# A change to a kernel

A Trainium2 kernel in Tile. Each change is traced through the code before it is run; then its result is given, and at the end why.

## The inputs

From the reference program:

~~~python
D_MODEL = 2048
BATCH = 1
SEQ = 256
DEPTH = 1
CONV_CH = 1024
CONV_KERNEL = 31
N_HEADS = 8
HEAD_DIM = 128
ATTN_WIDTH = N_HEADS * HEAD_DIM
ROT_DIM = HEAD_DIM // 4
ROPE_THETA = 500000.0
MOBA_BLOCK = 256
MOBA_TOPK = 3
Q_CHUNK = 64
N_BRANCH = 2
D_FF = 5632
FFN_CONV = 3
LN_EPS = 1e-5
DEEPNORM_ALPHA = (2.0 * DEPTH) ** 0.25
DEEPNORM_BETA = (8.0 * DEPTH) ** -0.25
IN_SPLITS = [2 * CONV_CH,
             2 * CONV_CH + ATTN_WIDTH,
             2 * CONV_CH + 2 * ATTN_WIDTH,
             2 * CONV_CH + 3 * ATTN_WIDTH]
IN_COLS = 2 * CONV_CH + 3 * ATTN_WIDTH + N_BRANCH * D_MODEL
kernel_name = "hybrid_conformer_moba_convffn_deepnorm_adaln"
_first_inputs = setup_inputs
_narrow_inputs = setup_inputs
~~~

The reference program's inputs, by name, type and shape:

~~~text
x: float32 [1, 256, 2048]
c: float32 [1, 2048]
w_ada: float32 [1, 2048, 12288]
b_ada: float32 [1, 12288]
w_in: float32 [1, 2048, 9216]
conv_dw_w: float32 [1, 31, 1024]
conv_dw_b: float32 [1, 1024]
conv_ln_g: float32 [1, 1024]
conv_ln_b: float32 [1, 1024]
w_conv_out: float32 [1, 1024, 2048]
b_conv_out: float32 [1, 2048]
w_attn_out: float32 [1, 1024, 2048]
w_out: float32 [1, 2048, 2048]
ln1_g: float32 [1, 2048]
ln1_b: float32 [1, 2048]
w_up: float32 [1, 2048, 11264]
ffn_dw_w: float32 [1, 3, 5632]
ffn_dw_b: float32 [1, 5632]
w_down: float32 [1, 5632, 2048]
ln2_g: float32 [1, 2048]
ln2_b: float32 [1, 2048]
~~~

## The kernel

This version passes the check below.

~~~python
from collections import deque
from contextlib import ExitStack
import concourse.bass as bass
import concourse.tile as tile
from concourse import mybir
from concourse._compat import with_exitstack
F32 = mybir.dt.float32
F32R = mybir.dt.float32r
AF = mybir.ActivationFunctionType
OP = mybir.AluOpType
AX = mybir.AxisListType
PSUM = bass.MemoryType.PSUM
D = 2048
S = 256
KT = D // 128
CC = 1024
CT = CC // 128
CK = 31
H = 8
HD = 128
ROT = 32
FF = 5632
FT = FF // 128
EPS = 1e-5
ALPHA = 2.0 ** 0.25
QSCALE = HD ** -0.5
NEG = -1e30
@with_exitstack
def layer_kernel(ctx: ExitStack, tc: tile.TileContext, x, c, w_ada, b_ada, w_in, conv_dw_w, conv_dw_b,
                 conv_ln_g, conv_ln_b, w_conv_out, b_conv_out, w_attn_out, w_out, ln1_g, ln1_b,
                 w_up, ffn_dw_w, ffn_dw_b, w_down, ln2_g, ln2_b, k_ident, k_mask, k_rope, out):
    nc = tc.nc
    x = x[0]
    w_ada, b_ada, w_in, w_conv_out, w_attn_out, w_out, w_up, w_down = (
        t[0] for t in (w_ada, b_ada, w_in, w_conv_out, w_attn_out, w_out, w_up, w_down))
    conv_dw_w, ffn_dw_w = conv_dw_w[0], ffn_dw_w[0]
    ln2_g, ln2_b = ln2_g[0], ln2_b[0]
    cst = ctx.enter_context(tc.tile_pool(name="cst", bufs=1))
    big = ctx.enter_context(tc.tile_pool(name="big", bufs=1))
    st = ctx.enter_context(tc.tile_pool(name="st", bufs=5))
    wk = ctx.enter_context(tc.tile_pool(name="wk", bufs=2))
    ps = ctx.enter_context(tc.tile_pool(name="ps", bufs=2, space=PSUM))
    def pst(name, tag="m"):
        return ps.tile([128, 512], F32, tag=tag, name=name, bufs=6 if tag == "a" else 2)
    def slot(i, shape, dt, name):
        return big.tile(shape, dt, tag=f"h{i}", name=name)
    def traced():
        return nc.cur_bb.bb.instructions
    def order(a, b):
        tc.add_manual_dep(b, a.name, mybir.DependencyInfo(mybir.DependencyClass.NoSync, mybir.DependencyReason.DATA),
                          reason="issue order")
    lazy = set()
    def idle(op):
        lazy.add(op.ins.name)
    def keep_order(start, engines=(mybir.EngineType.DVE, mybir.EngineType.Activation)):
        last = {}
        for ins in list(traced())[start:]:
            if ins.engine in engines:
                if ins.engine in last:
                    order(last[ins.engine], ins)
                last[ins.engine] = ins
        return last
    def wide(i, dt, name):
        return [slot(i + j, [128, 8, 256], dt, f"{name}{j}") for j in range(2)]
    ident = cst.tile([128, 128], F32, name="ident")
    rows = slot(13, [128, 6, 128], F32, "rows")
    nc.scalar.dma_start(rows[0:16, 0], c.rearrange("o (r p) -> (o r) p", p=128))
    nc.scalar.dma_start(ident, k_ident)
    nc.scalar.dma_start(rows[0:96, 1], b_ada.rearrange("(r p) -> r p", p=128))
    xr = [slot(i, [128, D], F32, f"xr{i}") for i in (11, 16)]
    def load_x(a, b):
        prev = [i for i in traced() if i.engine == mybir.EngineType.SP][-1]
        for t in range(2):
            op = nc.sync.dma_start(xr[t][:, a * 128:b * 128], x[t * 128:(t + 1) * 128, a * 128:b * 128])
            order(prev, op.ins)
    def columns(name, i, n):
        p = pst(name + "_ps")
        nc.tensor.transpose(p[:, :n], rows[:n, i], ident[:n, :n])
        t = cst.tile([128, n], F32, name=name)
        return t, p[:, :n]
    def vec(ap):
        return ap.rearrange("o (r p) -> (o r) p", p=128)
    ccol, p = columns("ccol", 0, 16)
    nc.scalar.activation(ccol, p, AF.Silu)
    bada, p = columns("bada", 1, 96)
    nc.scalar.copy(bada, p)
    ones = cst.tile([128, 128], F32, name="ones")
    nc.gpsimd.memset(ones, 1.0)
    mask = cst.tile([128, 256], F32, name="mask")
    ropec = cst.tile([128, 256], F32, name="ropec")
    ropes = cst.tile([128, 256], F32, name="ropes")
    rows2 = wk.tile([44, 128], F32, name="rows2", bufs=1)
    def load_vectors():
        prev = [i for i in traced() if i.engine == mybir.EngineType.SP][-1]
        def put(dst, src):
            nc.gpsimd.dma_start(dst, src)
        r0 = 0
        for ap, n in ((conv_dw_b, 8), (conv_ln_g, 8), (conv_ln_b, 8), (b_conv_out, 16), (ln1_g, 16), (ln1_b, 16),
                      (ffn_dw_b, 44)):
            put(rows[r0:r0 + n, 2], vec(ap))
            r0 += n
        cwr = conv_dw_w.rearrange("k (r p) -> (k r) p", p=128)
        fwr = ffn_dw_w.rearrange("k (r p) -> (k r) p", p=128)
        put(rows[:, 3], cwr[:128])
        put(rows[:120, 4], cwr[128:])
        put(rows[:88, 5], fwr[:88])
        put(rows2, fwr[88:])
        put(mask, k_mask)
        put(ropec, k_rope[0])
        put(ropes, k_rope[1])
    xT = wide(0, F32, "xT")
    def turn_x(a, b, late=False):
        for k in range(a, b, 2):
            p = pst("px", "m")
            for j in range(2):
                for t in range(2):
                    op = nc.tensor.transpose(p[:, j * 256 + t * 128:j * 256 + t * 128 + 128],
                                             xr[t][:, (k + j) * 128:(k + j + 1) * 128], ident)
                    if late:
                        idle(op)
            nc.scalar.copy(xT[k // 8][:, k % 8:k % 8 + 2], p.rearrange("p (a b) -> p a b", a=2))
    def cwcol(k, t):
        i = k * CT + t
        return cw[i // 128][:, i % 128:i % 128 + 1]
    def fwcol(k, t):
        i = k * FT + t
        return fw[i // 88][:, i % 88:i % 88 + 1]
    mod = cst.tile([128, 96], F32, name="mod")
    ada_done = [0]
    pieces, spare, EA = [0], [0], 1
    LZ = 99
    later = []
    quiet = [False]
    cap = [9]
    def ada(cols, done, n=None):
        n = n or 1024 // len(cols)
        piece = pieces[0]
        pieces[0] += 1
        w = n * len(cols)
        m = 1024 // w
        acc_all = wk.tile([128, 1024], F32, tag="acc", name="acc", bufs=2)
        acc = acc_all[:, :w]
        row = cols[0] >= 5 * D
        if row:
            nc.gpsimd.memset(acc, 0.0)
            nc.gpsimd.dma_start(acc[0:1], b_ada[cols[0]:cols[0] + n].rearrange("(o n) -> o n", o=1))
        for k0 in range(0, KT, m):
            if piece < EA:
                raw = slot((8, 9, 10, 12, 14, 15)[spare[0] % 6], [128, 1024], F32, "araw")
                spare[0] += 1
            else:
                raw = st.tile([128, 1024], F32, tag="raw", name="araw")
            for j in range(m):
                src = w_ada[(k0 + j) * 128:(k0 + j + 1) * 128]
                if len(cols) == 2:
                    src = src[:, cols[0]:cols[0] + 4096].rearrange("p (a b) -> p a b", a=2)[:, :, :n]
                    nc.sync.dma_start(raw[:, j * w:(j + 1) * w].rearrange("p (a b) -> p a b", a=2), src)
                else:
                    nc.sync.dma_start(raw[:, j * w:(j + 1) * w], src[:, cols[0]:cols[0] + n])
            for j in range(m):
                k = k0 + j
                r = raw[:, j * w:(j + 1) * w]
                if not cols[0]:
                    h = acc_all[:, (k % 2) * 512:(k % 2) * 512 + 512]
                    if k < 2:
                        nc.vector.tensor_scalar(h, r, ccol[:, k:k + 1], None, OP.mult)
                    else:
                        nc.vector.scalar_tensor_tensor(h, r, ccol[:, k:k + 1], h, OP.mult, OP.add)
                    if k == KT - 1:
                        nc.vector.tensor_tensor(acc, acc, h, OP.add)
                elif k == 0 and not row:
                    nc.scalar.activation(acc, r, AF.Copy, scale=ccol[:, 0:1])
                else:
                    op = nc.vector.scalar_tensor_tensor(acc, r, ccol[:, k:k + 1], acc, OP.mult, OP.add)
                    if ada_done[0] >= LZ:
                        idle(op)
            yield 1.15 if k0 else 0.1
        later.append([3, lambda: done(acc, cols, n)])
        ada_done[0] += 1
        yield 0.3
    def to_columns(acc, cols, n, quick=False):
        w = n * len(cols)
        red = wk.tile([128, 8], F32, tag="red", name="red")
        junk = wk.tile([128, 128], F32, tag="junk", name="junk", bufs=1)
        for b in range(w // 512):
            p = pst("pa")
            for i in range(4):
                j = b * 4 + i
                nc.tensor.transpose(p[:, i * 128:(i + 1) * 128], acc[:, j * 128:(j + 1) * 128], ident)
            if quick:
                nc.vector.tensor_reduce(red[:, b * 4:b * 4 + 4], p.rearrange("p (a b) -> p a b", a=4), AX.X, OP.add)
            else:
                for i in range(4):
                    j = b * 4 + i
                    nc.scalar.activation(junk, p[:, i * 128:(i + 1) * 128], AF.Copy, accum_out=red[:, j:j + 1])
        m = n // 128
        for i, c0 in enumerate(cols):
            a = c0 // 128
            if (a // 16) % 3 == 0:
                nc.vector.tensor_tensor(mod[:, a:a + m], red[:, i * m:(i + 1) * m], bada[:, a:a + m], OP.add)
            else:
                nc.vector.scalar_tensor_tensor(mod[:, a:a + m], red[:, i * m:(i + 1) * m], 1.0, bada[:, a:a + m],
                                               OP.add, OP.add)
    uh, ul = wide(2, F32R, "uh"), wide(4, F32R, "ul")
    def split(hi, lo, src, tmp=None):
        nc.scalar.copy(hi, src)
        nc.vector.tensor_tensor(lo, src, hi.bitcast(F32), OP.subtract)
    def make_u(acc, cols, n):
        start = len(traced())
        to_columns(acc, cols, n, True)
        if not cols[0]:
            ready.append(chunk(in_src(0)[:128], 1024, True))
        for k in range(cols[0] // 128, cols[0] // 128 + n // 128):
            h, j = divmod(k, 8)
            t = wk.tile([128, 256], F32, tag="t", bufs=4, name="u")
            sc, sh = mod[:, 16 + k:17 + k], mod[:, k:k + 1]
            nc.scalar.activation(t, xT[h][:, j], AF.Identity, bias=sh, scale=sc)
            split(uh[h][:, j], ul[h][:, j], t)
        if not cols[0]:
            for ins in keep_order(start).values():
                head.enter_context(tc.issue_after(ins))
    ready, head = [], ExitStack()
    gate2 = []
    ada_q = deque()
    bg_q = deque()
    att_q = deque()
    for i in range(2):
        ada_q.append(ada([i * 256, D + i * 256], make_u, 256))
    for i in range(1, 4):
        ada_q.append(ada([i * 512, D + i * 512], make_u))
    g1 = cst.tile([128, 16], F32, name="g1")
    def make_g1(acc, cols, n):
        to_columns(acc, cols, n)
        a = cols[0] // 128
        nc.vector.tensor_scalar(g1[:, a - 32:a - 24], mod[:, a:a + 8], 1.0 / ALPHA, None, OP.mult)
    for i in range(2):
        ada_q.append(ada([2 * D + i * 1024], make_g1))
    u2h, u2l, after_ln1 = [], [], []
    def make_u2(acc, cols, n):
        to_columns(acc, cols, n)
        k0 = (cols[0] - 3 * D) // 128
        u2_cols(k0)
        after_ln1.append(k0)
        if normed[0] > k0:
            u2_tiles(k0, min(4, normed[0] - k0))
    x1 = []
    def x1_tokens():
        x1.extend(slot((8, 10)[t], [128, D], F32, f"x1_{t}") for t in range(2))
        for k in range(0, KT, 2):
            for j in range(2):
                h, i = divmod(k + j, 8)
                idle(nc.scalar.activation(xT[h][:, i], xT[h][:, i], AF.Identity, bias=l1b[:, k + j:k + j + 1],
                                     scale=l1g[:, k + j:k + j + 1]))
            yield 0.3
        yield 1.0
        for k in range(0, KT, 2):
            p = pst("px1")
            for t in range(2):
                for j in range(2):
                    nc.tensor.transpose(p[:, t * 256 + j * 128:t * 256 + j * 128 + 128],
                                        xT[(k + j) // 8][:, (k + j) % 8, t * 128:(t + 1) * 128], ident)
            for t in range(2):
                nc.scalar.copy(x1[t][:, k * 128:k * 128 + 256], p[:, t * 256:t * 256 + 256])
            yield 0.5
    normed = [0]
    us = cst.tile([128, 16], F32, name="us")
    ub = cst.tile([128, 16], F32, name="ub")
    def u2_cols(k0):
        ks = slice(k0, k0 + 4)
        t2, s2 = mod[:, 48 + k0:52 + k0], mod[:, 64 + k0:68 + k0]
        nc.vector.tensor_tensor(us[:, ks], l1g[:, ks], s2, OP.mult)
        nc.vector.tensor_tensor(ub[:, ks], l1b[:, ks], s2, OP.mult)
        nc.vector.tensor_tensor(ub[:, ks], ub[:, ks], t2, OP.add)
    def u2_tiles(k0, n=4):
        for k in range(k0, k0 + n):
            h, j = divmod(k, 8)
            t = wk.tile([128, 256], F32, tag="t", bufs=4, name="u2")
            if k < 2:
                nc.scalar.activation(u2h[h][:, j], xT[h][:, j], AF.Identity, bias=ub[:, k:k + 1], scale=us[:, k:k + 1])
                nc.scalar.activation(t, xT[h][:, j], AF.Identity, bias=ub[:, k:k + 1], scale=us[:, k:k + 1])
                nc.vector.tensor_tensor(u2l[h][:, j], t, u2h[h][:, j].bitcast(F32), OP.subtract)
                continue
            nc.scalar.activation(t, xT[h][:, j], AF.Identity, bias=ub[:, k:k + 1], scale=us[:, k:k + 1])
            split(u2h[h][:, j], u2l[h][:, j], t)
        if k0 + n == KT:
            bg_q.append(x1_tokens())
    for i in range(4):
        ada_q.append(ada([3 * D + i * 512, 4 * D + i * 512], make_u2))
    for i in range(2):
        ada_q.append(ada([5 * D + i * 1024], lambda acc, cols, n: gate2.append(acc)))
    def drain(q):
        while q:
            for _ in q[0]:
                pass
            q.popleft()
    def ada_until(n):
        while ada_done[0] < n:
            if next(ada_q[0], None) is None:
                ada_q.popleft()
        finish(ada_done[0] - n)
    def finish(keep=0):
        while len(later) > keep:
            later.pop(0)[1]()
    def tick():
        for e in later:
            e[0] -= 1
        while later and later[0][0] <= 0:
            later.pop(0)[1]()
    class Rate:
        def __init__(self):
            self.left = 0.0
        def step(self, q, amount):
            self.left += amount
            while q and self.left > 0:
                r = next(q[0], None)
                if r is None:
                    q.popleft()
                else:
                    self.left -= r
            if not q:
                self.left = 0.0
    rates = {"ada": 0.0, "bg": 0.0, "att": 0.7}
    r_ada, r_bg, r_att = Rate(), Rate(), Rate()
    def chunk(src, width, two=False):
        n = src.shape[0] // 128
        raw = st.tile([128, 1024], F32, tag="raw", name="wraw")[:, :n * width]
        if n > 1:
            nc.sync.dma_start(raw.rearrange("p (j c) -> p j c", j=n), src.rearrange("(j p) c -> p j c", j=n))
        elif two:
            nc.sync.dma_start(raw.rearrange("p (a b) -> p a b", a=2), src)
        else:
            nc.sync.dma_start(raw, src)
        if not quiet[0]:
            tick()
        wh = st.tile([128, 1024], F32R, tag="wh", name="wh", bufs=3)[:, :n * width]
        wl = st.tile([128, 1024], F32R, tag="wl", name="wl", bufs=3)[:, :n * width]
        nc.scalar.copy(wh, raw)
        nc.vector.tensor_tensor(wl, raw, wh.bitcast(F32), OP.subtract)
        if ada_done[0] < cap[0] and not quiet[0]:
            r_ada.step(ada_q, rates["ada"])
        r_att.step(att_q, rates["att"])
        r_bg.step(bg_q, rates["bg"])
        return wh, wl
    def feat(banks, part, wh, wl, ah, al, first, last):
        for i in range(len(banks) * part, len(banks) * (part + 1)):
            o = banks[i // 2][:, (i % 2) * 256:(i % 2) * 256 + 256]
            cs = slice(i * 128, (i + 1) * 128)
            nc.tensor.matmul(o, wh[:, cs], ah, start=first and i % 2 == 0, stop=False, skip_group_check=True)
            nc.tensor.matmul(o, wh[:, cs], al, start=False, stop=False, skip_group_check=True)
            nc.tensor.matmul(o, wl[:, cs], ah, start=False, stop=last, skip_group_check=True)
    def toks(banks, part, wh, wl, ah, al, first, last):
        ts = slice(part * 128, (part + 1) * 128)
        m, width = len(banks) // 2, wh.shape[1]
        for n in range(m):
            cs = slice(n * 512, min((n + 1) * 512, width))
            o = banks[part * m + n][:, :cs.stop - cs.start]
            nc.tensor.matmul(o, ah[:, ts], wh[:, cs], start=first, stop=False)
            nc.tensor.matmul(o, al[:, ts], wh[:, cs], start=False, stop=False)
            nc.tensor.matmul(o, ah[:, ts], wl[:, cs], start=False, stop=last)
    def group(rows, src, ah, al, fn, two=False, tags="aaaa", need=None, ready=(), hold=0, width=None):
        banks = [pst(f"acc{i}{t}", t) for i, t in enumerate(tags)]
        held, width = [], width or 256 * len(tags)
        ready, n = list(ready), 1024 // width
        for k in range(rows[0], rows[-1] + 1, n):
            for j in range(k, k + n):
                if need:
                    need(j)
            w = ready.pop(0) if ready else chunk(src[k * 128:(k + n) * 128], width, two)
            for j in range(n):
                cs = slice(j * width, (j + 1) * width)
                held.append((w[0][:, cs], w[1][:, cs], ah(k + j), al(k + j), k + j == rows[0],
                             k + j == rows[-1]))
            if k == rows[0] and len(rows) > 1 or rows[-1] - hold < k + n - 1 < rows[-1]:
                continue
            start = len(traced())
            for part in range(2):
                for h in held:
                    fn(banks, part, *h)
            if hold and k + n > rows[-1]:
                keep_order(start, (mybir.EngineType.PE,))
            held = []
        return banks
    lin = slot(6, [128, 8, 256], F32, "lin")
    gat = slot(7, [128, 8, 256], F32, "gat")
    qk = [slot(8, [128, 8, 256], F32, "q"), slot(9, [128, 8, 256], F32, "k")]
    v = slot(10, [128, 2, 1024], F32, "v")
    hcs = []
    gates = [None, None]
    def flat(t):
        return t.rearrange("p a b -> p (a b)")
    def in_src(g):
        if g < 2:
            return w_in[:, :2 * CC].rearrange("k (a b) -> k a b", a=2)[:, :, g * 512:(g + 1) * 512]
        return w_in[:, g * 1024:(g + 1) * 1024]
    def store(g):
        if g < 2:
            return [flat(lin)[:, g * 1024:g * 1024 + 512], flat(lin)[:, g * 1024 + 512:g * 1024 + 1024],
                    flat(gat)[:, g * 1024:g * 1024 + 512], flat(gat)[:, g * 1024 + 512:g * 1024 + 1024]]
        if g < 4:
            return [flat(qk[g - 2])[:, i * 512:(i + 1) * 512] for i in range(4)]
        if g == 4:
            return [flat(v)[:, i * 512:(i + 1) * 512] for i in range(4)]
        i, j = divmod(g - 5, 2)
        if gates[i] is None:
            gates[i] = wide((14, 12)[i], F32, f"g{'ab'[i]}")
        return [flat(gates[i][j])[:, b * 512:(b + 1) * 512] for b in range(4)]
    def uk(t):
        return lambda k: t[k // 8][:, k % 8]
    seen = set()
    def in_item(g, k0, k1):
        banks = group(list(range(k0, k1)), in_src(g), uk(uh), uk(ul), toks if g == 4 else feat, two=g < 2,
                      need=lambda k: ada_until(1 if k < 2 else k // 4 + 2), ready=ready)
        dst = store(g)
        last = k1 == KT
        with tc.high_priority():
            for i in range(4):
                if g in seen:
                    nc.vector.tensor_tensor(dst[i], banks[i], dst[i], OP.add)
                else:
                    nc.scalar.copy(dst[i], banks[i])
        if last and g >= 5:
            for i in range(4):
                nc.scalar.activation(dst[i], dst[i], AF.Sigmoid)
        seen.add(g)
        if last:
            if g < 2:
                if not hcs:
                    hcs.append(slot(11, [128, 8, 286], F32, "hc"))
                    nc.vector.memset(hcs[0][:, :, 0:30], 0.0)
                hc = hcs[0]
                a = slice(g * 4, g * 4 + 4)
                nc.scalar.activation(gat[:, a], gat[:, a], AF.Sigmoid)
                nc.vector.tensor_tensor(hc[:, a, 30:286], lin[:, a], gat[:, a], OP.mult)
                bg_q.append(conv(g))
                if g == 1:
                    bg_q.append(conv_norm())
            elif g < 4:
                att_q.append(rope(g - 2))
            elif g == 4:
                att_q.append(attention())
    cacc, chi = [None], []
    pr = wk.tile([128, 2, 2, 256], F32, name="pr", bufs=1)
    def conv(g):
        hc = hcs[0]
        if g == 0:
            cacc[0] = slot(16, [128, 8, 256], F32, "cacc")
        for c0 in (g * 4, g * 4 + 2):
            o = cacc[0][:, c0:c0 + 2]
            for k in range(CK):
                if c0 == 6 and k == CK - 10:
                    quiet[0] = True
                if k == 0:
                    for i in range(2):
                        nc.scalar.activation(o[:, i], hc[:, c0 + i, 0:256], AF.Identity, bias=cb[:, c0 + i:c0 + i + 1],
                                             scale=cwcol(0, c0 + i))
                    continue
                for i in range(2):
                    src, w = hc[:, c0 + i, k:k + 256], cwcol(k, c0 + i)
                    if k % 6 == 0:
                        nc.vector.scalar_tensor_tensor(o[:, i], src, w, o[:, i], OP.mult, OP.add)
                    else:
                        nc.scalar.activation(pr[:, k % 2, i], src, AF.Copy, scale=w)
                if k % 6:
                    nc.vector.tensor_tensor(o, o, pr[:, k % 2], OP.add)
                yield 0.65
    def conv_norm():
        a = cacc[0]
        pm = pst("pm")
        for t in range(CT):
            nc.tensor.matmul(pm[:, :256], ones, a[:, t], start=t == 0, stop=t == CT - 1)
        mean, rstd = pr[:, 0, 0], pr[:, 0, 1]
        nc.scalar.activation(mean, pm[:, :256], AF.Copy, scale=1.0 / CC)
        yield 0.8
        pv = pst("pv")
        sq = slot(7, [128, 8, 256], F32, "sq")
        CN = 4
        for t in range(0, CT, CN):
            ts = slice(t, t + CN)
            nc.vector.tensor_tensor(a[:, ts], a[:, ts], mean[:, None, :].to_broadcast([128, CN, 256]), OP.subtract)
            nc.scalar.activation(sq[:, ts], a[:, ts], AF.Square)
            for j in range(t, t + CN):
                nc.tensor.matmul(pv[:, :256], ones, sq[:, j], start=j == 0, stop=j == CT - 1)
        nc.scalar.activation(mean[:, 0:1], sq[:, 7, 0:1], AF.Sqrt)
        yield 2.7
        nc.vector.tensor_scalar(rstd, pv[:, :256], 1.0 / CC, EPS, OP.mult, OP.add)
        nc.scalar.activation(rstd, rstd, AF.Sqrt)
        yield 0.8
        nc.vector.reciprocal(rstd, rstd)
        yield 2.5
        chi.append(slot(7, [128, 8, 256], F32R, "chi"))
        chi.append(slot(8, [128, 8, 256], F32R, "clo"))
        for t, n in ((0, 1), (1, 1), (2, 2), (4, 2), (6, 2)):
            ts = slice(t, t + n)
            nc.vector.tensor_tensor(a[:, ts], a[:, ts], rstd[:, None, :].to_broadcast([128, n, 256]), OP.mult)
            for j in range(t, t + n):
                nc.scalar.activation(a[:, j], a[:, j], AF.Silu, bias=clb[:, j:j + 1], scale=clg[:, j:j + 1])
            split(chi[0][:, ts], chi[1][:, ts], a[:, ts])
        yield 5.6
        quiet[0] = False
    rps = []
    def rope(i):
        t = qk[i]
        if not rps:
            rps.append(slot(6, [128, 2, 2, 2, 256], F32, "rp"))
        rp = rps[0][:, i]
        for j in range(4):
            a = j * 32
            nc.gpsimd.dma_start(rp[a:a + 32, 0], t[0:32, 2 * j:2 * j + 2])
            nc.gpsimd.dma_start(rp[a:a + 16, 1], t[16:32, 2 * j:2 * j + 2])
            nc.gpsimd.dma_start(rp[a + 16:a + 32, 1], t[0:16, 2 * j:2 * j + 2])
        yield 0.1
        nc.vector.tensor_tensor(rp[:, 0], rp[:, 0], ropec[:, None, :].to_broadcast([128, 2, 256]), OP.mult)
        nc.vector.tensor_tensor(rp[:, 1], rp[:, 1], ropes[:, None, :].to_broadcast([128, 2, 256]), OP.mult)
        nc.vector.tensor_tensor(rp[:, 0], rp[:, 0], rp[:, 1], OP.add)
        for j in range(4):
            nc.gpsimd.dma_start(t[0:32, 2 * j:2 * j + 2], rp[j * 32:j * 32 + 32, 0])
        yield 1.8
    oh = []
    def attention():
        q, k = qk
        pp = slot(7, [128, 5, 384], F32, "pp")
        oh.append(slot(6, [128, 8, 256], F32R, "ohi"))
        def head(h):
            s01 = pst("s01")
            s0, s1 = s01[:, 0:128], s01[:, 128:384]
            nc.tensor.matmul(s0, q[:, h, 0:128], k[:, h, 0:128], start=True, stop=True)
            nc.tensor.matmul(s1, q[:, h, 128:256], k[:, h], start=True, stop=True)
            p = pp[:, h % 2]
            nc.vector.tensor_tensor(p[:, 0:128], s0, mask[:, 128:256], OP.add)
            nc.vector.tensor_tensor(p[:, 128:384], s1, mask, OP.add)
            mx = wk.tile([128, 6], F32, tag="mx", name="mx")
            nc.vector.tensor_reduce(mx[:, 0:1], p[:, 0:128], AX.X, OP.max)
            nc.vector.tensor_reduce(mx[:, 1:2], p[:, 128:384], AX.X, OP.max)
            nc.vector.tensor_scalar(mx[:, 2:4], mx[:, 0:2], -QSCALE, None, OP.mult)
            rg = (p[:, 0:128], p[:, 128:384])
            for i in range(2):
                nc.scalar.activation(rg[i], rg[i], AF.Exp, bias=mx[:, 2 + i:3 + i], scale=QSCALE,
                                     accum_out=mx[:, 4 + i:5 + i])
            nc.vector.reciprocal(mx[:, 4:6], mx[:, 4:6])
            for i in range(2):
                nc.scalar.activation(rg[i], rg[i], AF.Copy, scale=mx[:, 4 + i:5 + i])
        def turn(h):
            tp = pst("tp")
            for a in range(3):
                nc.tensor.transpose(tp[:, a * 128:(a + 1) * 128], pp[:, h % 2, a * 128:(a + 1) * 128], ident)
            nc.scalar.copy(pp[:, 2 + h % 3], tp[:, :384])
        def tail(h):
            pt = pp[:, 2 + h % 3]
            o = pst("po")
            hs = slice(h * 128, (h + 1) * 128)
            nc.tensor.matmul(o[:, :256], v[:, 0, hs], pt[:, 0:256], start=True, stop=False, skip_group_check=True)
            nc.tensor.matmul(o[:, 128:256], v[:, 1, hs], pt[:, 256:384], start=False, stop=True,
                             skip_group_check=True)
            split(oh[0][:, h], q[:, h], o[:, :256])
        for h in range(H + 2):
            if h < H:
                head(h)
                yield 1.2
            if 0 < h <= H:
                turn(h - 1)
                yield 0.2
            if h > 1:
                tail(h - 2)
                yield 0.2
        oh.append(slot(9, [128, 8, 256], F32R, "olo"))
        for i in range(4):
            cs = slice(i * 512, (i + 1) * 512)
            nc.vector.tensor_copy(flat(oh[1])[:, cs], flat(q)[:, cs])
    ra0 = 1.0
    G0 = 4
    ra, rb = 0.35, 1.5
    items = [(g, 0, 2, 1.0, 0.0) for g in range(G0)] + [(g, 2, 4, ra0, 0.0) for g in range(G0)]
    items += [(g, 0, 4, ra0, 0.0) for g in range(G0, 9)]
    items += [(0, 4, 8, ra0, 0.0), (1, 4, 8, ra0, 0.0), (2, 4, 12, ra0, 0.0), (3, 4, 12, ra0, 0.0),
              (0, 8, KT, ra0, 0.0), (1, 8, KT, ra, rb), (2, 12, KT, ra, rb), (3, 12, KT, ra, rb)]
    items += [(g, 4, KT, ra, rb) for g in range(4, 9)]
    for _ in range(8):
        next(ada_q[0])
    load_x(0, 4)
    turn_x(0, 4)
    ada_until(1)
    plan = {}
    for i, n in enumerate((5, 4, 6)):
        plan.setdefault(n, []).append(lambda i=i: load_x(4 * i + 4, 4 * i + 8))
    plan.setdefault(6, []).append(load_vectors)
    for i, n in enumerate((8, 11, 12)):
        plan.setdefault(n, []).append(lambda i=i: turn_x(4 * i + 4, 4 * i + 8, True))
    for i, (g, k0, k1, ra, rb) in enumerate(items):
        rates["ada"], rates["bg"] = ra, rb
        in_item(g, k0, k1)
        head.close()
        ready.clear()
        for f in plan.get(i, ()):
            f()
        if i == 12:
            vecs, p = columns("vecs", 2, 116)
            nc.scalar.copy(vecs, p)
            cb, clg, clb, bco, l1g, l1b, fb = (vecs[:, a:b] for a, b in
                                               ((0, 8), (8, 16), (16, 24), (24, 40), (40, 56), (56, 72), (72, 116)))
            cw = []
            for i, n in ((3, 128), (4, 120)):
                t, p = columns(f"cw{i}", i, n)
                nc.scalar.copy(t, p)
                cw.append(t)
            fw0, p = columns("fw0", 5, 88)
            nc.scalar.copy(fw0, p)
            p = pst("fw1_ps")
            nc.tensor.transpose(p[:, :44], rows2, ident[:44, :44])
            fw1 = cst.tile([128, 44], F32, name="fw1")
            nc.scalar.copy(fw1, p[:, :44])
            fw = [fw0, fw1]
    drain(att_q)
    rates["ada"] = 0.1
    ga, gb = gates
    for g in range(2):
        banks = group(list(range(8)), w_attn_out[:, g * 1024:(g + 1) * 1024], lambda k: oh[0][:, k],
                      lambda k: oh[1][:, k], feat)
        for i in range(4):
            b = flat(gb[g])[:, i * 512:(i + 1) * 512]
            nc.vector.tensor_tensor(b, banks[i], b, OP.mult)
    rates["ada"] = 0.5
    mh, ml = wide(2, F32R, "mh"), wide(4, F32R, "ml")
    for g in range(2):
        src = w_conv_out[:, g * 1024:(g + 1) * 1024]
        banks = group(list(range(8)), src, lambda k: chi[0][:, k], lambda k: chi[1][:, k], feat)
        for i in range(4):
            cs = slice(i * 512, (i + 1) * 512)
            a, b = flat(ga[g])[:, cs], flat(gb[g])[:, cs]
            for j in range(2):
                t = 2 * i + j
                nc.vector.scalar_tensor_tensor(ga[g][:, t], banks[i][:, j * 256:j * 256 + 256],
                                               bco[:, g * 8 + t:g * 8 + t + 1], ga[g][:, t], OP.add, OP.mult)
            nc.vector.tensor_tensor(a, a, b, OP.add)
            split(flat(mh[g])[:, cs], flat(ml[g])[:, cs], a)
    ln1 = slot(9, [128, 4, 256], F32, "ln1")
    m0, la, lb, lc = (ln1[:, i] for i in range(4))
    def stats(t):
        d = xT[t // 8][:, t % 8]
        sq = wk.tile([128, 256], F32, tag="t", bufs=4, name="sq1")
        nc.scalar.activation(sq, d, AF.Square)
        nc.tensor.matmul(stat[0], ones, d, start=t == 0, stop=t == KT - 1, skip_group_check=True)
        nc.tensor.matmul(stat[1], ones, sq, start=False, stop=t == KT - 1, skip_group_check=True)
        return sq
    def ln1_tiles():
        for t in range(8):
            nc.vector.tensor_tensor(xT[0][:, t], xT[0][:, t], m0, OP.subtract)
            stats(t)
            yield 0.34
    up_src = w_up.rearrange("k (a b) -> k a b", a=2)
    NB = 9
    rates["bg"] = 0.5
    rates["ada"] = 0.9
    cuts = (0, 8, 12, 16)
    for t0, t1 in zip(cuts, cuts[1:]):
        nt = t1 - t0
        if t1 == 16:
            rates["ada"] = 0.6
        banks = group(list(range(KT)), w_out[:, t0 * 128:t1 * 128], uk(mh), uk(ml), feat, tags="a" * (nt // 2),
                      hold=4 if t1 == 16 else 0)
        if t1 == 16:
            rates["ada"] = 0.0
            for k in range(3):
                src = up_src[k * 128:(k + 1) * 128, :, 0:512]
                ready.append(chunk(src, 1024, True))
            zone = len(traced())
        for i in range(nt):
            t = t0 + i
            d = xT[t // 8][:, t % 8]
            nc.vector.scalar_tensor_tensor(d, banks[i // 2][:, (i % 2) * 256:(i % 2) * 256 + 256], g1[:, t:t + 1], d,
                                           OP.mult, OP.add)
        if t0 == 0:
            pm = pst("pm0")
            for t in range(2):
                nc.tensor.matmul(pm[:, :256], ones, xT[0][:, t], start=t == 0, stop=t == 1)
            nc.scalar.activation(m0, pm[:, :256], AF.Copy, scale=1.0 / 256)
            for h in range(2):
                nc.vector.tensor_tensor(xT[1][:, h * 4:h * 4 + 4], xT[1][:, h * 4:h * 4 + 4],
                                        m0[:, None, :].to_broadcast([128, 4, 256]), OP.subtract)
            pms = pst("pms")
            stat = [pms[:, :256], pms[:, 256:]]
            bg_q.append(ln1_tiles())
        else:
            for t in range(t0, t1):
                sq = stats(t)
        if t0 == 8:
            nc.scalar.activation(lc[:, 0:1], sq[:, 0:1], AF.Sqrt)
            ada_until(NB)
            drain(bg_q)
    def norm(k, n, center):
        o = xT[k // 8][:, k % 8:k % 8 + n]
        op = nc.vector.tensor_tensor(o, o, (lc if center else la)[:, None, :].to_broadcast([128, n, 256]),
                                     OP.subtract if center else OP.mult)
        if k >= 2:
            idle(op)
    def norm_rest():
        for k in range(2, KT):
            norm(k, 1, True)
            norm(k, 1, False)
            if k // 4 * 4 in after_ln1:
                u2_tiles(k, 1)
            normed[0] = k + 1
            yield 1.0
    def normed_until(k):
        while normed[0] <= k:
            next(rest)
    nc.scalar.activation(lb, stat[0], AF.Square, scale=1.0 / D)
    nc.vector.tensor_scalar(la, stat[1], 1.0 / D, EPS / ALPHA ** 2, OP.mult, OP.add)
    nc.scalar.activation(lc, stat[0], AF.Copy, scale=1.0 / D)
    nc.vector.tensor_tensor(la, la, lb, OP.subtract)
    nc.scalar.activation(la, la, AF.Sqrt)
    norm(0, 2, True)
    nc.vector.reciprocal(la, la)
    norm(0, 1, False)
    norm(1, 1, False)
    u2h += wide(14, F32R, "u2h")
    u2l += wide(12, F32R, "u2l")
    u2_tiles(0, 2)
    last = keep_order(zone)
    normed[0] = 2
    after = ExitStack()
    for ins in last.values():
        after.enter_context(tc.issue_after(ins))
    rest = norm_rest()
    bg_q.append(rest)
    NP = 7
    free = [2, 3, 4, 5, 6, 7, 9, 11, 16]
    pslots, hslots = free[:NP], free[NP:] + free[:NP] + [0, 1]
    part, hid = {}, []
    hist = []
    def up_need(k):
        normed_until(k)
        ada_until(max(NB, k // 4 + 8))
    def up_item(g, k0, k1):
        src = up_src[:, :, g * 512:(g + 1) * 512]
        banks = group(list(range(k0, k1)), src, uk(u2h), uk(u2l), feat, two=True, tags=("aaaa", "aamm")[len(hist) % 2],
                      need=up_need, ready=() if hist else ready)
        hist.append(g)
        fresh = g not in part
        if k1 < KT or not fresh:
            if fresh:
                part[g] = slot(pslots[g], [128, 8, 256], F32, "part")
            p = part[g]
            for i in range(4):
                pc = flat(p)[:, i * 512:(i + 1) * 512]
                if fresh:
                    nc.scalar.copy(pc, banks[i])
                else:
                    nc.vector.tensor_tensor(pc, banks[i], pc, OP.add)
        if k1 < KT:
            return
        hid.append(slot(hslots[g], [128, 8, 256], F32R, "hid"))
        for i in range(4):
            f = g * 4 + i
            a, val = (banks[j // 2][:, (j % 2) * 256:(j % 2) * 256 + 256] if fresh else p[:, j] for j in (i, i + 4))
            t = wk.tile([128, 256], F32, tag="t", bufs=4, name="ffa")
            nc.scalar.activation(t, a, AF.Identity, bias=fb[:, f:f + 1], scale=fwcol(2, f))
            nc.vector.scalar_tensor_tensor(t[:, 1:256], a[:, 0:255], fwcol(1, f), t[:, 1:256], OP.mult, OP.add)
            nc.vector.scalar_tensor_tensor(t[:, 2:256], a[:, 0:254], fwcol(0, f), t[:, 2:256], OP.mult, OP.add)
            nc.scalar.activation(t, t, AF.Silu)
            nc.vector.tensor_tensor(t, t, val, OP.mult)
            split(hid[g][:, i], hid[g][:, 4 + i], t)
    cap[0] = 99
    rates["bg"] = 0.5
    fitems = [(g, 0, 8) for g in range(NP)]
    fitems += [(g, 8 if g < NP else 0, KT) for g in range(FT // 4)]
    for i, it in enumerate(fitems):
        rates["ada"] = 0.9 if ada_done[0] < 11 else 0.35 if i < 2 * NP else 0.35
        up_item(*it)
        after.close()
        rates["bg"] = 0.3
    drain(bg_q)
    lrows = [slot(i, [128, D], F32, n) for i, n in ((14, "l2g"), (15, "l2b"))]
    for r, src in zip(lrows, (ln2_g, ln2_b)):
        nc.gpsimd.dma_start(r, bass.AP(tensor=src.tensor, offset=src.offset, ap=[[0, 128], [1, D]]))
    l2g, l2b = lrows
    g2row = slot(12, [128, D], F32, "g2row")
    inv = cst.tile([128, 1], F32, name="inv")
    nc.vector.memset(inv, 1.0 / ALPHA)
    def gate_row(k):
        if k != FT - 8:
            return
        drain(ada_q)
        finish()
        for i in range(4):
            p = pst("pg")
            nc.tensor.matmul(p, ones, gate2[i // 2][:, (i % 2) * 512:(i % 2) * 512 + 512], start=True, stop=True)
            nc.scalar.activation(g2row[:, i * 512:i * 512 + 512], p, AF.Identity, bias=inv, scale=1.0 / ALPHA)
    def finish_rows(t):
        mv = cst.tile([128, nc.vector.BN_AGGR_DIM], F32, name=f"mv{t}")
        nc.vector.bn_aggr(mv, bst[t])
        rs = cst.tile([128, 1], F32, name=f"rs{t}")
        nc.vector.tensor_scalar(rs, mv[:, 1:2], EPS / ALPHA ** 2, None, OP.add)
        nc.scalar.activation(rs, rs, AF.Sqrt)
        start = len(traced())
        edge = (0, 1024, 2048) if t == 0 else (0, 1152, 1728, 2048)
        for cs in map(slice, edge, edge[1:]):
            nc.vector.scalar_tensor_tensor(x1[t][:, cs], x1[t][:, cs], mv[:, 0:1], l2g[:, cs], OP.subtract, OP.mult)
            if t == 0 and cs.start == 0:
                continue
            if cs.stop == edge[1 if t else 2]:
                nc.vector.reciprocal(rs, rs)
            for ds in (cs,) if t else map(slice, edge, edge[1:]):
                nc.vector.scalar_tensor_tensor(x1[t][:, ds], x1[t][:, ds], rs, l2b[:, ds], OP.mult, OP.add)
                nc.sync.dma_start(out[0, t * 128:(t + 1) * 128, ds], x1[t][:, ds])
        if t:
            keep_order(start, (mybir.EngineType.DVE,))
    C2 = 1792
    rates["ada"] = 0.35
    nst = [0, 0]
    bst = [cst.tile([128, 4 if C2 == 1536 else 5, nc.vector.BN_STATS_DIM], F32, name=f"bst{t}") for t in range(2)]
    for g, (c0, c1) in enumerate(((0, 1024), (1024, C2), (C2, 2048))):
        banks = group(list(range(FT)), w_down[:, c0:c1], lambda k: hid[k // 4][:, k % 4],
                      lambda k: hid[k // 4][:, 4 + k % 4], toks, tags=("aaaa", "mm" if C2 == 1536 else "mmaa", "aa")[g], width=c1 - c0,
                      hold=12 if g == 2 else 0,
                      need=None if g else gate_row)
        if g == 0:
            yt = slot(13, [128, 4, 512], F32, "yt")
        m = len(banks) // 2
        for t in range(2):
            for n in range(m):
                cs = slice(c0 + n * 512, min(c0 + (n + 1) * 512, c1))
                y = yt[:, 2 * t + n, :cs.stop - cs.start]
                nc.vector.tensor_tensor(y, banks[m * t + n][:, :cs.stop - cs.start], g2row[:, cs], OP.mult)
                nc.vector.tensor_tensor(x1[t][:, cs], x1[t][:, cs], y, OP.add)
                nc.vector.bn_stats(bst[t][:, nst[t]], x1[t][:, cs])
                nst[t] += 1
            if g == 2:
                finish_rows(t)
    for engine, w in ((mybir.EngineType.DVE, 8), (mybir.EngineType.Activation, 2),
                      (mybir.EngineType.PE, 1)):
        seq = [i for i in traced() if i.engine == engine]
        for n, i in enumerate(seq):
            if w and n >= w and i.name in lazy:
                order(seq[n - w], i)
_INS = ['x', 'c', 'w_ada', 'b_ada', 'w_in', 'conv_dw_w', 'conv_dw_b', 'conv_ln_g', 'conv_ln_b',
        'w_conv_out', 'b_conv_out', 'w_attn_out', 'w_out', 'ln1_g', 'ln1_b',
        'w_up', 'ffn_dw_w', 'ffn_dw_b', 'w_down', 'ln2_g', 'ln2_b']
_OUTS = [((1, 256, 2048), 'float32')]
def _constants():
    import numpy as np
    pos = np.arange(S, dtype=np.float32)
    inv = np.float32(500000.0) ** (-np.arange(0, ROT, 2, dtype=np.float32) / np.float32(ROT))
    ang = (pos[:, None] * inv[None, :].astype(np.float32)).astype(np.float32)
    cos, sin = np.cos(ang).T, np.sin(ang).T
    rope = np.stack([np.concatenate([cos, cos] * 4), np.concatenate([-sin, sin] * 4)]).astype(np.float32)
    mask = np.zeros((128, 256), np.float32)
    mask[:, 128:] = np.where(np.arange(128)[None, :] <= np.arange(128)[:, None], 0.0, NEG)
    return {"k_ident": np.eye(128, dtype=np.float32), "k_mask": mask, "k_rope": rope}
def kernel(**inputs):
    import numpy as _np
    import concourse.bacc as _bacc
    import concourse.tile as _tile
    from concourse import mybir as _mybir
    from concourse.bass_utils import run_bass_kernel_spmd as _run
    nc = _bacc.Bacc("TRN2", target_bir_lowering=False, num_devices=1)
    consts = _constants()
    arrays, args = {}, []
    for name in _INS + list(consts):
        a = _np.ascontiguousarray(inputs[name] if name in inputs else consts[name])
        arrays[f"in_{name}_dram"] = a
        args.append(nc.dram_tensor(f"in_{name}_dram", a.shape, _mybir.dt.from_np(a.dtype), kind="ExternalInput").ap())
    for i, (shape, dtype) in enumerate(_OUTS):
        dt = _mybir.dt.from_np(_np.dtype(dtype))
        args.append(nc.dram_tensor(f"out_{i}_dram", shape, dt, kind="ExternalOutput").ap())
    with _tile.TileContext(nc, schedule_with_timeline_sim=True) as tc:
        layer_kernel(tc, *args)
    r = _run(nc, [arrays], core_ids=[0])
    return r.results[0]["out_0_dram"]
~~~

## The check

Each version is built for the chip and then run in the instruction-level simulator with its race detector on. The run must end, and the outputs must be finite and agree with the reference within bounds. A version can fail by a data race, a semaphore race, a deadlock, NaN or inf, wrong values, a read of memory that it has not written, or a refusal by the build. The simulator fills memory that was never written with NaN and refuses most reads of bytes that still belong to an earlier tile. Tile gives a tile its slot at its first write; tiles of one tag take their slots in the order in which the code first writes them, while other ready work may be reordered; a deadlock over slots is found when the kernel is built.

## Change 1, to the kernel above

~~~diff
--- before.py
+++ after.py
@@ -764,7 +764,7 @@
     fitems = [(g, 0, 8) for g in range(NP)]
     fitems += [(g, 8 if g < NP else 0, KT) for g in range(FT // 4)]
     for i, it in enumerate(fitems):
-        rates["ada"] = 0.9 if ada_done[0] < 11 else 0.35 if i < 2 * NP else 0.35
+        rates["ada"] = 0.62 if ada_done[0] < 11 else 0.35
         up_item(*it)
         after.close()
         rates["bg"] = 0.3
~~~

### Trace

1. The diff has one hunk. In the `fitems` loop, `rates["ada"]` while `ada_done[0] < 11` drops from 0.9 to 0.62; otherwise it stays 0.35 (the old conditional had 0.35 on both arms). No shape or index changes. What moves is the trace position of adaLN pieces 10 and 11 (`make_u2` for k0=8 and k0=12). They touch tags `raw`, `acc` (bufs 2), PSUM tag `m` (bufs 2), `mod`, `u2h` and `u2l`.

2. Pieces: 5 `make_u`, 2 `make_g1`, 4 `make_u2`, 2 gate pieces, so 13. `ada_until(NB)` with NB=9 leaves `ada_done` at 9 before the up phase, and `cap[0]` = 9 blocks further steps until it becomes 99. Pieces 10 and 11 remain for `up_need`, which asks `max(9, k//4+8)`: 9 for k<8, 10 for k=8..11, 11 for k=12..15.

3. Cost of a piece: w=1024, m=1, so 16 loads yield 0.1 + 15*1.15, then 0.3: 17.65. Piece 11 increments `ada_done` once about 17.65 + 17.35 = 35.0 has been charged. `Rate.left` starts at or below 0 and above about -1.15. Any head start on piece 10 is at most a yield or two, about 1.25.

4. Chunks: item 0 has k=0..7, three taken from `ready`, so 5 call `chunk`. Items 1..6 have 8 each, giving 53 before item 7. Item 7 is `(0, 8, 16)`; its k=8..11 are chunks 54..57.
Old rate: 35.0/0.9 is about 39 chunks, in item 5, whose k stays below 8.
New rate: 53*0.62 = 32.9 at the start of item 7, 34.1 after chunk 55, 35.3 after chunk 57. Piece 11 completes near chunk 57. Even with the most favourable head start it is about chunk 55, and `later` then holds `done` for three ticks, to chunk 58. `need(12)` comes before that chunk.

5. Is `make_u2` for k0=12 still traced before its columns are read? `ada_until(11)` at k=12 advances the generator if needed and calls `finish`, which runs `to_columns`, `u2_cols(12)` and `u2_tiles`. `normed_until(12)` ran first, so `normed[0] > 12` and tile 12 is produced. By values the order is sound; later k come from `norm_rest` through `after_ln1`.

6. Can `to_columns` get its PSUM bank there? It does `p = pst("pa")`, tag `m`, 2 slots. Item 7 has `len(hist)` = 7, so its tags are `("aaaa", "aamm")[1]` = `aamm`: banks 2 and 3 are the two `m` slots. `group` skips the flush at k=8 (`k == rows[0]`) and flushes at k=9. `feat` part 1 then writes `banks[2]` and `banks[3]`. Flushes at k=10 and 11 follow. Both `m` slots are therefore taken before `need(12)` traces `pa`.

7. When is an `m` slot released? Its readers are the additions `nc.vector.tensor_tensor(pc, banks[i], pc, OP.add)` after the loop. Those need the k=15 matmuls, and so the matmuls of k=12..15 into the same banks. Matmul k=12 reads `u2h[1][:, 4]` and `u2l[1][:, 4]`, made from `us[:, 12]` and `ub[:, 12]`, which read `mod[:, 60]` and `mod[:, 76]`. Those `mod` columns are written from `red`, reduced from `pa`. `pa` waits for the slot. The cycle is closed: pa -> mod -> u2 tile 12 -> matmul 12..15 -> evacuation -> slot -> pa.

8. Could reordering break it? First writes within a tag follow code order, so `pa` cannot precede `acc2m`/`acc3m`, and no other `m` slot exists: 6 `a` + 2 `m` fill the 8 banks that the Trainium skill's PSUM page gives. High priority or free engines supply no bank.

9. Does piece 10 meet the same trap? It finishes near 17.35/0.62 = 28 chunks, with `done` around items 3 and 4. Those items use k<8 only, so a `pa` inside an `aamm` item waits for evacuation without feeding that item. It closes.

10. Remaining places. `acc`: pieces 12 and 13 are first written after `done` of pieces 10 and 11, so the two slots rotate. `x1_tokens` costs 7.4, about 25 chunks at 0.3, and ends long before `hid[9]` takes slot 0 in item 16. Gate pieces are forced by `drain(ada_q)` in `gate_row`. The `issue_after` edges end after item 0. All close.

11. Ranking: the slot cycle in item 7 is certain, since it follows from trace order alone and slot allocation meets it while the kernel is built. No data, values or race can be reached before it. Forecast: deadlock over the `m` PSUM slots.

Verdict before the run: it deadlocks (chance of passing: 4 in 100).

### Result

The version deadlocked.

~~~text
DeadlockException: Deadlock detected!
Tile l2g_14151 (needed by I-14153, InstDMACopy from kernel.py::774) is waiting for a slot of tag 'h14' of pool 'big' (bufs=1); all of that tag's slots are held by u2h0_7971.
Tile acc_11881 (needed by I-11882, InstMemset from kernel.py::145) is waiting for a slot of tag 'acc' (without tag= or offset=, a tile's tag is its name) of pool 'wk' (bufs=2); all of that tag's slots are held by acc_10070, acc_9072.
Tile l2b_14152 (needed by I-14154, InstDMACopy from kernel.py::774) is waiting for a slot of tag 'h15' of pool 'big' (bufs=1); all of that tag's slots are held by u2h1_7972.
Tile pa_10025 (needed by I-10026, InstMatmult from kernel.py::189) is waiting for a slot of tag 'm' of pool 'ps' (bufs=2); all of that tag's slots are held by acc2m_9895, acc3m_9896.
Tile wh_10176 (needed by I-10178, InstTensorCopy from kernel.py::337) is waiting for a slot of tag 'wh' (without tag= or offset=, a tile's tag is its name) of pool 'st' (bufs=3); all of that tag's slots are held by wh_10066, wh_10109, wh_10141.
Tile wraw_10378 (needed by I-10379, InstDMACopy from kernel.py::330) is waiting for a slot of tag 'raw' of pool 'st' (bufs=5); all of that tag's slots are held by wraw_10174, wraw_10247, wraw_10255, wraw_10314, wraw_10346.
If the tiles on a line above must be live at the same time, raise bufs= for their tag or give some of them another tag.
  line 865, in kernel: with _tile.TileContext(nc, schedule_with_timeline_sim=True) as tc:
~~~

## Trying a fix

Steps 6 and 7 found it: `pa_10025` waits for tag `m`, whose 2 slots `acc2m_9895` and `acc3m_9896` are item 7's banks, and these wait for tile 12 of `u2h`. The `acc`, `wh`, `raw`, `h14` and `h15` lines are downstream. `make_u2` must precede the banks.

~~~diff
--- before.py
+++ after.py
@@ -732,4 +732,5 @@
         ada_until(max(NB, k // 4 + 8))
     def up_item(g, k0, k1):
+        ada_until(max(NB, (k1 - 1) // 4 + 8))
         src = up_src[:, :, g * 512:(g + 1) * 512]
         banks = group(list(range(k0, k1)), src, uk(u2h), uk(u2l), feat, two=True, tags=("aaaa", "aamm")[len(hist) % 2],
~~~

Item 7 now finishes 11 pieces before its banks are taken, so `pa` gets an `m` slot after item 5 evacuates; item 6 uses only `a`. Items 0 to 6 ask for 9, which is already reached, so the lower rate stays. By count all 16 tiles are normed before item 7. `x1_tokens` starts later, but needs about 25 chunks and ends well before item 16 takes slot 0. The remaining risk is a slot order that shifts with the later pieces. Chance of passing: 89 in 100.

The patched version passed the check.

The run confirms that finishing 11 pieces before item 7's banks breaks the cycle; the patched version was not run on a chip. It cures the fault and keeps the 0.62 rate. It gives up the pacing of piece 11's last steps, which are traced at once at the start of item 7, outside that rate. No second place needs it: `in_item` takes `aaaa` banks, and gate pieces never call `to_columns`.

## Why change 1 failed

Tiles of one tag take their slots in code order, as the check states, so a tile that feeds an item's later matmuls must be traced before that item takes the last slots of its tag, if the item holds those slots until these matmuls have run.

Before the change, 0.9 charged the 35.0 in about 39 chunks. Piece 11's `done` then came about three chunks later, still in item 5, whose k stays below 8. That rate protected these lines; `up_need` alone did not.

On a chip. The build stops while the instructions are being ordered, so no program exists and nothing reaches a chip.

The trace in hindsight. The forecast was right, by the real cause. Steps 4, 6 and 7 decided it, and the patched version bears them out: it moves only the point at which the pieces are forced, and passes.

Step 5 has one false phrase: "later k come from `norm_rest` through `after_ln1`". Item 0 forces `normed[0]` to at least 8. The next 48 chunks at 0.3 add 14.4 of budget, enough for the remaining 8 tiles. So `normed[0]` is 16 before item 7, and `u2_tiles(12, 4)` writes all of tiles 12..15 itself. The cycle stands either way.

Step 1 is too narrow: the gate pieces 12 and 13 and `x1_tokens`, which follow piece 11, are traced later too; this does not touch the cycle. The `Rate.left` residue was bounded, not computed, and the bound sufficed.

To carry over. When a change alters a trace-time pacing rate, sum the yields against the chunks to see in which item each deferred piece lands. Then check whether it asks for a slot of a tag whose slots this item already holds in full, while the item still needs the piece's result to release them.
